# Reordering of the head-pair pipeline in the layer-0 attention loop across the scalar, vector and tensor engines

A Trainium2 kernel in raw Bass, reviewed for correctness before it was run.

## The reference

~~~python
import math
import jax, jax.numpy as jnp
from jax import lax
import numpy as np
D_MODEL = 1024
BATCH = 1
SEQ = 512
DEPTH = 2
GRID_W = 64
CTX_LEN = 256
N_EVEN = (DEPTH + 1) // 2
N_ODD = DEPTH // 2
EPS = 1e-6
NA_HEADS = 8
NA_HEAD_DIM = 64
D_A = NA_HEADS * NA_HEAD_DIM
NA_WIN_H_MAX = 8
NA_WIN_W = 16
D_B = 512
CONV_WIDTH = 31
D_IN_AB = 3 * D_A + 2 * D_B
ML_HEADS = 8
ML_QK_DIM = 64
ML_V_DIM = 128
D_CQK = ML_HEADS * ML_QK_DIM
D_CV = ML_HEADS * ML_V_DIM
ML_SHORT_CONV = 5
ML_CHUNK = 128
D_IN_C = 2 * D_CQK + 2 * D_CV + 4 * ML_HEADS
ROPE_BASE = 10000.0
D_FF = ((math.ceil(8 * D_MODEL / 3) + 255) // 256) * 256
kernel_name = 'hybrid_na_conformer_mlstm_dit_block'
def rms_norm(x, g):
    xf = x.astype(jnp.float32)
    y = xf * lax.rsqrt(jnp.mean(xf * xf, axis=-1, keepdims=True) + EPS)
    return (y * g.astype(jnp.float32)).astype(x.dtype)
def layer_norm(x, g, b):
    xf = x.astype(jnp.float32)
    mu = jnp.mean(xf, axis=-1, keepdims=True)
    var = jnp.mean(jnp.square(xf - mu), axis=-1, keepdims=True)
    y = (xf - mu) * lax.rsqrt(var + EPS)
    return (y * g.astype(jnp.float32) + b.astype(jnp.float32)).astype(x.dtype)
def modulate(x, g, shift, scale):
    return rms_norm(x, g) * (1 + scale) + shift
def depthwise_conv(x, w, b):
    width = w.shape[0]
    pad = width // 2
    y = lax.conv_general_dilated(x, w[:, None, :].astype(x.dtype), window_strides=(1,),
                                 padding=[(pad, width - 1 - pad)],
                                 dimension_numbers=('NWC', 'WIO', 'NWC'),
                                 feature_group_count=x.shape[-1])
    return y + b
def rope_1d(xa, pos):
    nf = xa.shape[-1] // 2
    inv = ROPE_BASE ** (-jnp.arange(nf, dtype=jnp.float32) / nf)
    ang = pos.astype(jnp.float32)[:, None] * inv[None, :]
    cos = jnp.cos(ang)[None, :, None, :]
    sin = jnp.sin(ang)[None, :, None, :]
    x1 = xa[..., :nf].astype(jnp.float32)
    x2 = xa[..., nf:].astype(jnp.float32)
    return jnp.concatenate([x1 * cos - x2 * sin, x1 * sin + x2 * cos], axis=-1).astype(xa.dtype)
def axial_rope(x, row_pos, col_pos):
    half = x.shape[-1] // 2
    return jnp.concatenate([rope_1d(x[..., :half], row_pos), rope_1d(x[..., half:], col_pos)], axis=-1)
def swiglu(h, w_gate, w_up, w_down):
    return (jax.nn.silu(h @ w_gate) * (h @ w_up)) @ w_down
def neighbourhood_attention(q, k, v, k_ctx, v_ctx, rpb):
    B, T, H, dh = q.shape
    rows = T // GRID_W
    win_h = min(NA_WIN_H_MAX, rows)
    n_loc = win_h * NA_WIN_W
    qg = q.reshape(B, rows, GRID_W, H, dh)
    kg = k.reshape(B, rows, GRID_W, H, dh)
    vg = v.reshape(B, rows, GRID_W, H, dh)
    col = jnp.arange(GRID_W)
    c0 = jnp.clip(col - NA_WIN_W // 2, 0, GRID_W - NA_WIN_W)
    col_idx = c0[:, None] + jnp.arange(NA_WIN_W)[None, :]
    col_rel = col_idx - col[:, None] + (NA_WIN_W - 1)
    rpb_cols = rpb[:, :, col_rel]
    def row_block(r):
        r0 = jnp.clip(r - win_h // 2, 0, rows - win_h)
        q_r = lax.dynamic_index_in_dim(qg, r, axis=1, keepdims=False)
        k_rows = lax.dynamic_slice_in_dim(kg, r0, win_h, axis=1)
        v_rows = lax.dynamic_slice_in_dim(vg, r0, win_h, axis=1)
        k_win = k_rows[:, :, col_idx]
        v_win = v_rows[:, :, col_idx]
        s_loc = jnp.einsum('bchd,bacwhd->bhcaw', q_r, k_win).astype(jnp.float32)
        row_rel = r0 + jnp.arange(win_h) - r + (NA_WIN_H_MAX - 1)
        bias = jnp.take(rpb_cols, row_rel, axis=1).transpose(0, 2, 1, 3)
        s_loc = (s_loc + bias[None].astype(jnp.float32)).reshape(B, H, GRID_W, n_loc)
        s_ctx = jnp.einsum('bchd,bnhd->bhcn', q_r, k_ctx).astype(jnp.float32)
        p = jax.nn.softmax(jnp.concatenate([s_loc, s_ctx], axis=-1), axis=-1).astype(v.dtype)
        p_loc = p[..., :n_loc].reshape(B, H, GRID_W, win_h, NA_WIN_W)
        p_ctx = p[..., n_loc:]
        return (jnp.einsum('bhcaw,bacwhd->bchd', p_loc, v_win)
                + jnp.einsum('bhcn,bnhd->bchd', p_ctx, v_ctx))
    o = lax.map(row_block, jnp.arange(rows))
    return o.transpose(1, 0, 2, 3, 4).reshape(B, T, H * dh)
def na_conv_mixer(h_lat, h_ctx, w_in, q_g, k_g, rpb, conv_w, conv_b, ln_g, ln_b, w_out, ctx_out):
    def project(h):
        B, T, _ = h.shape
        q, k, v, u, gt = jnp.split(h @ w_in, [D_A, 2 * D_A, 3 * D_A, 3 * D_A + D_B], axis=-1)
        heads = lambda a: a.reshape(B, T, NA_HEADS, NA_HEAD_DIM)
        q = rms_norm(heads(q), q_g) * NA_HEAD_DIM ** -0.5
        k = rms_norm(heads(k), k_g)
        return q, k, heads(v), u * jax.nn.sigmoid(gt)
    def conv_module(glu):
        y = depthwise_conv(glu, conv_w, conv_b)
        return jax.nn.silu(layer_norm(y, ln_g, ln_b))
    qc, kc, vc, glu_c = project(h_ctx)
    ql, kl, vl, glu_l = project(h_lat)
    att_lat = neighbourhood_attention(ql, kl, vl, kc, vc, rpb)
    out_lat = jnp.concatenate([att_lat, conv_module(glu_l)], axis=-1) @ w_out
    out_ctx = None
    if ctx_out:
        B, N = qc.shape[:2]
        s = jnp.einsum('bnhd,bmhd->bhnm', qc, kc).astype(jnp.float32)
        p = jax.nn.softmax(s, axis=-1).astype(vc.dtype)
        att_c = jnp.einsum('bhnm,bmhd->bnhd', p, vc).reshape(B, N, D_A)
        out_ctx = jnp.concatenate([att_c, conv_module(glu_c)], axis=-1) @ w_out
    return out_lat, out_ctx
def mlstm_chunkwise(q, k, v, ig, lf, state, return_h):
    B, H, T, dk = q.shape
    L = min(ML_CHUNK, T)
    nc = T // L
    def chunks(a):
        a = a.astype(jnp.float32).reshape(a.shape[:2] + (nc, L) + a.shape[3:])
        return jnp.moveaxis(a, 2, 0)
    causal = jnp.tril(jnp.ones((L, L), dtype=bool))
    def step(carry, xs):
        S, n, m = carry
        qc, kc, vc, igc, lfc = xs
        b = jnp.cumsum(lfc, axis=-1)
        b_end = b[..., -1]
        w_end = b_end[..., None] - b + igc
        m_new = jnp.maximum(b_end + m, jnp.max(w_end, axis=-1))
        decay = jnp.exp(b_end + m - m_new)
        wk = jnp.exp(w_end - m_new[..., None])
        S_new = decay[..., None, None] * S + jnp.einsum('bhl,bhlk,bhlv->bhkv', wk, kc, vc)
        n_new = decay[..., None] * n + jnp.einsum('bhl,bhlk->bhk', wk, kc)
        if not return_h:
            return (S_new, n_new, m_new), None
        g = b + m[..., None]
        dmat = jnp.where(causal, b[..., :, None] - b[..., None, :] + igc[..., None, :], -jnp.inf)
        m_q = jnp.maximum(g, jnp.max(dmat, axis=-1))
        p = jnp.exp(dmat - m_q[..., None]) * jnp.einsum('bhik,bhjk->bhij', qc, kc)
        inter = jnp.exp(g - m_q)
        num = inter[..., None] * jnp.einsum('bhik,bhkv->bhiv', qc, S) + jnp.einsum('bhij,bhjv->bhiv', p, vc)
        den = inter * jnp.einsum('bhik,bhk->bhi', qc, n) + jnp.sum(p, axis=-1)
        h = num / jnp.maximum(jnp.abs(den), jnp.exp(-m_q))[..., None]
        return (S_new, n_new, m_new), h
    carry, h = lax.scan(step, state, (chunks(q), chunks(k), chunks(v), chunks(ig), chunks(lf)))
    if return_h:
        h = jnp.moveaxis(h, 0, 2).reshape(B, H, T, -1)
    return h, carry
def mlstm_mixer(h_lat, h_ctx, w_in, conv_w, conv_b, gate_b, norm_g, w_out, row_pos, col_pos, ctx_out):
    def project(h, use_rope):
        B, T, _ = h.shape
        qk, v, o, gates = jnp.split(h @ w_in, [2 * D_CQK, 2 * D_CQK + D_CV, 2 * D_CQK + 2 * D_CV], axis=-1)
        qk = jax.nn.silu(depthwise_conv(qk, conv_w, conv_b))
        q, k = jnp.split(qk, 2, axis=-1)
        q = q.reshape(B, T, ML_HEADS, ML_QK_DIM) * ML_QK_DIM ** -0.5
        k = k.reshape(B, T, ML_HEADS, ML_QK_DIM)
        if use_rope:
            q = axial_rope(q, row_pos, col_pos)
            k = axial_rope(k, row_pos, col_pos)
        v = v.reshape(B, T, ML_HEADS, ML_V_DIM)
        heads = lambda a: jnp.transpose(a, (0, 2, 1, 3))
        g = jnp.transpose(gates.astype(jnp.float32) + gate_b.astype(jnp.float32), (0, 2, 1))
        ig_f, ig_b, fg_f, fg_b = jnp.split(g, 4, axis=1)
        return (heads(q), heads(k), heads(v), o, ig_f, ig_b,
                jax.nn.log_sigmoid(fg_f), jax.nn.log_sigmoid(fg_b))
    rev = lambda a: jnp.flip(a, axis=2)
    qc, kc, vc, oc, igf_c, igb_c, lff_c, lfb_c = project(h_ctx, False)
    ql, kl, vl, ol, igf_l, igb_l, lff_l, lfb_l = project(h_lat, True)
    B, H = ql.shape[:2]
    zero = (jnp.zeros((B, H, ML_QK_DIM, ML_V_DIM), jnp.float32),
            jnp.zeros((B, H, ML_QK_DIM), jnp.float32),
            jnp.zeros((B, H), jnp.float32))
    hcf, st_f = mlstm_chunkwise(qc, kc, vc, igf_c, lff_c, zero, ctx_out)
    hcb, st_b = mlstm_chunkwise(rev(qc), rev(kc), rev(vc), rev(igb_c), rev(lfb_c), zero, ctx_out)
    hlf, _ = mlstm_chunkwise(ql, kl, vl, igf_l, lff_l, st_f, True)
    hlb, _ = mlstm_chunkwise(rev(ql), rev(kl), rev(vl), rev(igb_l), rev(lfb_l), st_b, True)
    def finish(h, o):
        Bh, Hh, T, dv = h.shape
        h = rms_norm(jnp.transpose(h, (0, 2, 1, 3)), norm_g.reshape(Hh, dv)).reshape(Bh, T, Hh * dv)
        return (h.astype(o.dtype) * jax.nn.sigmoid(o)) @ w_out
    out_lat = finish(hlf + rev(hlb), ol)
    out_ctx = finish(hcf + rev(hcb), oc) if ctx_out else None
    return out_lat, out_ctx
def setup_inputs(seed: int = 0) -> dict:
    key = jax.random.key(seed)
    ks = iter(jax.random.split(key, 40))
    nrm = lambda shape, s: jax.random.normal(next(ks), shape, jnp.float32) * s
    D = D_MODEL
    inp = {}
    inp['x'] = nrm((BATCH, SEQ, D), 1.0)
    inp['c'] = nrm((BATCH, D), 1.0)
    inp['ctx'] = nrm((BATCH, CTX_LEN, D), 1.0)
    inp['c_ctx'] = nrm((D,), 1.0)
    inp['ada_w'] = nrm((DEPTH, D, 6 * D), 0.5 * D ** -0.5)
    inp['ada_b'] = nrm((DEPTH, 6 * D), 0.02)
    inp['norm_mix_g'] = 1.0 + nrm((DEPTH, D), 0.02)
    inp['norm_ffn_g'] = 1.0 + nrm((DEPTH, D), 0.02)
    inp['ffn_w_gate'] = nrm((DEPTH, D, D_FF), D ** -0.5)
    inp['ffn_w_up'] = nrm((DEPTH, D, D_FF), D ** -0.5)
    inp['ffn_w_down'] = nrm((DEPTH, D_FF, D), D_FF ** -0.5)
    inp['ab_w_in'] = nrm((N_EVEN, D, D_IN_AB), D ** -0.5)
    inp['na_q_norm_g'] = 1.0 + nrm((N_EVEN, NA_HEAD_DIM), 0.02)
    inp['na_k_norm_g'] = 1.0 + nrm((N_EVEN, NA_HEAD_DIM), 0.02)
    inp['na_rpb'] = nrm((N_EVEN, NA_HEADS, 2 * NA_WIN_H_MAX - 1, 2 * NA_WIN_W - 1), 0.1)
    inp['conv_w'] = nrm((N_EVEN, CONV_WIDTH, D_B), CONV_WIDTH ** -0.5)
    inp['conv_b'] = nrm((N_EVEN, D_B), 0.02)
    inp['conv_ln_g'] = 1.0 + nrm((N_EVEN, D_B), 0.02)
    inp['conv_ln_b'] = nrm((N_EVEN, D_B), 0.02)
    inp['ab_w_out'] = nrm((N_EVEN, D_A + D_B, D), (D_A + D_B) ** -0.5)
    inp['ml_w_in'] = nrm((N_ODD, D, D_IN_C), D ** -0.5)
    inp['ml_conv_w'] = nrm((N_ODD, ML_SHORT_CONV, 2 * D_CQK), ML_SHORT_CONV ** -0.5)
    inp['ml_conv_b'] = nrm((N_ODD, 2 * D_CQK), 0.02)
    inp['ml_gate_b'] = jnp.concatenate([nrm((N_ODD, 2 * ML_HEADS), 0.1),
                                        3.0 + nrm((N_ODD, 2 * ML_HEADS), 0.5)], axis=-1)
    inp['ml_norm_g'] = 1.0 + nrm((N_ODD, D_CV), 0.02)
    inp['ml_w_out'] = nrm((N_ODD, D_CV, D), D_CV ** -0.5)
    return inp
def reference(x, c, ctx, c_ctx, ada_w, ada_b, norm_mix_g, norm_ffn_g, ffn_w_gate, ffn_w_up, ffn_w_down,
              ab_w_in, na_q_norm_g, na_k_norm_g, na_rpb, conv_w, conv_b, conv_ln_g, conv_ln_b, ab_w_out,
              ml_w_in, ml_conv_w, ml_conv_b, ml_gate_b, ml_norm_g, ml_w_out):
    T = x.shape[1]
    t = jnp.arange(T)
    row_pos = t // GRID_W
    col_pos = t % GRID_W
    s_lat = jax.nn.silu(c)
    s_ctx = jax.nn.silu(c_ctx)
    for l in range(DEPTH):
        last = l == DEPTH - 1
        j = l // 2
        mod_lat = (s_lat @ ada_w[l] + ada_b[l])[:, None, :]
        mod_ctx = s_ctx @ ada_w[l] + ada_b[l]
        sh1, sc1, g1, sh2, sc2, g2 = jnp.split(mod_lat, 6, axis=-1)
        csh1, csc1, cg1, csh2, csc2, cg2 = jnp.split(mod_ctx, 6, axis=-1)
        h_lat = modulate(x, norm_mix_g[l], sh1, sc1)
        h_ctx = modulate(ctx, norm_mix_g[l], csh1, csc1)
        if l % 2 == 0:
            out_lat, out_ctx = na_conv_mixer(h_lat, h_ctx, ab_w_in[j], na_q_norm_g[j], na_k_norm_g[j], na_rpb[j],
                                             conv_w[j], conv_b[j], conv_ln_g[j], conv_ln_b[j], ab_w_out[j],
                                             not last)
        else:
            out_lat, out_ctx = mlstm_mixer(h_lat, h_ctx, ml_w_in[j], ml_conv_w[j], ml_conv_b[j], ml_gate_b[j],
                                           ml_norm_g[j], ml_w_out[j], row_pos, col_pos, not last)
        x = x + g1 * out_lat
        x = x + g2 * swiglu(modulate(x, norm_ffn_g[l], sh2, sc2), ffn_w_gate[l], ffn_w_up[l], ffn_w_down[l])
        if not last:
            ctx = ctx + cg1 * out_ctx
            ctx = ctx + cg2 * swiglu(modulate(ctx, norm_ffn_g[l], csh2, csc2),
                                     ffn_w_gate[l], ffn_w_up[l], ffn_w_down[l])
    return x
_drawn_inputs = setup_inputs
def setup_inputs(seed=0):
    import zlib
    import numpy as np
    out = dict(_drawn_inputs(seed))
    spreads = {}
    factors = {'norm_mix_g': 8.0,
     'norm_ffn_g': 6.523,
     'na_q_norm_g': 8.0,
     'na_k_norm_g': 8.0,
     'na_rpb': 8.0,
     'conv_b': 8.0,
     'conv_ln_g': 24.254,
     'conv_ln_b': 25.829,
     'ml_conv_b': 64.0,
     'ml_norm_g': 64.0}
    for name, (base, spread) in spreads.items():
        noise = np.random.default_rng([zlib.crc32(name.encode()), seed]).standard_normal(out[name].shape)
        drawn = base * np.exp(spread * noise) if base else spread * noise
        out[name] = __import__('jax').numpy.asarray(drawn.astype(out[name].dtype))
    for name, factor in factors.items():
        out[name] = (out[name] * factor).astype(out[name].dtype)
    return out
~~~

## The kernel before

This version passed the check below.

Parts that the change does not touch are left out, as marked.

~~~python
import concourse.bass as bass
from concourse import mybir
from contextlib import ExitStack
import numpy as np
D = 1024
KT = D // 128
LAT, CTX = 512, 256
T = LAT + CTX
F = 2816
FT = F // 128
GD_END = 59
GROUPS = ((0, 8), (8, 8), (16, 6))
GRID = 64
ROWS = LAT // GRID
WIN = 16
TAPS = 31
MTAPS = 5
EPS = 1e-6
BIG = 1e30
CH = LAT // 128
NC = T // 128
R_V = 0
R_AB = R_V + 4
R_O0 = R_AB + 16
R_F0 = R_O0 + 8
R_ML = R_F0 + 2 * FT + 24
R_GATE = R_ML + 16
R_O1 = R_GATE + 8
R_F1 = R_O1 + 8
NR = R_F1 + 2 * FT + 24
SM = {}
# ... lines 32 to 37 left out
NSM = _at
CN = {}
# ... lines 40 to 44 left out
NCN = _at
KB_OFF = (0, 64, 192, 320, 448)
VSLOT = {1: 0, 2: 1, 3: 2, 5: 3, 6: 4, 0: 5, 4: 6}
VPIECES = ((1, 64, 128), (2, 192, 128), (3, 320, 128), (5, 512, 128), (6, 640, 128), (0, 0, 64), (4, 448, 64))
# ... lines 49 to 55 left out
def program(nc, A, out):
    f32, f32r = mybir.dt.float32, mybir.dt.float32r
    ACT, ALU, AX = mybir.ActivationFunctionType, mybir.AluOpType, mybir.AxisListType
    ctx = ExitStack()
    with ctx:
        def sb(name, shape, dt=f32):
            return ctx.enter_context(nc.sbuf_tensor(name, shape, dt))
        def sem(name):
            return ctx.enter_context(nc.semaphore(name))
        X = sb("X", [128, KT, T])
# ... lines 66 to 75 left out
        NSCR = 11000
        scr = sb("scr", [128, NSCR])
        PS = ctx.enter_context(nc.psum_tensor("PS", [128, 8, 512], f32))
        PSf = PS[:, :, :].rearrange("p b n -> p (b n)")
        G = [PSf[:, 0:1024], PSf[:, 1024:2048]]
        x_spill = nc.dram_tensor("x_spill", (128, KT, LAT), f32, kind="Internal").ap()
# ... lines 82 to 121 left out
        BX = (0, 448, 960)
# ... lines 123 to 208 left out
        NORM_T = (T, T, T, LAT)
# ... lines 210 to 233 left out
        def _(pool):
# ... lines 235 to 262 left out
            for n in range(16):
# ... lines 264 to 268 left out
                nc.gpsimd.tensor_tensor(rsel[0:48].rearrange("p (c i) -> p c i", c=CH), row, pick, ALU.mult)\
                    .then_inc(s_rs2, 1)
        def split_hi(act, half, j, first=False):
            act.wait_ge(s_raw[j], 16 * half + 16)
            if not first:
                act.wait_ge(s_gemm, 2 * half + (j - 1))
            nc.scalar.activation(w_hi[:, j], raw[:, j].rearrange("p (k n) -> p k n", k=KT), ACT.Copy).then_inc(s_hi, 1)
        def split_lo(dve, half, j):
            dve.wait_ge(s_hi, 2 * half + (j + 1))
            nc.vector.tensor_tensor(w_lo[:, j], raw[:, j].rearrange("p (k n) -> p k n", k=KT),
                                    w_hi[:, j].bitcast(f32), ALU.subtract).then_inc(s_lo, 1)
        def product(pe, half, j, m_hi, m_lo, cols, k_tiles=KT, first=False, part=None):
            k0, k1 = part or (0, k_tiles)
            if k0 == 0:
# ... lines 283 to 292 left out
            if k1 == k_tiles:
                last.then_inc(s_gemm, 1)
        BOTH = ((0, LAT), (LAT, T))
        ONLY = ((0, LAT),)
        SSA = PSf[:, 2048:2048 + T]
        SSB = PSf[:, 3072:3072 + T]
        ADP, ADM = PSf[:, 5 * 512:5 * 512 + 32], PSf[:, 0:16]
        PB, OB = (6, 2), (7, 3)
        ADQ = PSf[:, 5 * 512:5 * 512 + 8]
        ADA_UNIT = (0, 1, 2, 3, 5, 6, 7, 8)
        LAY_COLS = (BOTH, ONLY)
        SH1, SC1, G1, SH2, SC2, G2 = (8 * i for i in range(6))
        NORM_SH = (SH1, SH2, 48 + SH1, 48 + SH2)
        NORM_SC = (SC1, SC2, 48 + SC1, 48 + SC2)
        MOD_N = (1, 5, 17, 17)
        XUP = {1: R_O0 + 8, 2: R_ML, 3: R_O1 + 8}
# ... lines 309 to 320 left out
        def transpose_v(pe, i):
# ... lines 322 to 324 left out
            for b, c, size in VPIECES:
                s = VSLOT[b]
                last = nc.tensor.transpose(PSf[0:size, 2048 + 128 * s:2176 + 128 * s], vT[:, c:c + size], ident)
            last.then_inc(s_vX, 1)
        @block.scalar
        def _(act):
# ... lines 331 to 334 left out
            def norm(w):
# ... lines 336 to 352 left out
                for k in range(KT):
# ... lines 354 to 362 left out
                    act.wait_ge(s_naf, na)
                    nc.scalar.activation(h_hi[:, k, 0:cols], nt2[:, k % 2, 0:cols], ACT.Copy).then_inc(s_nhi, 1)
            def ffn(layer):
                cols = NORM_T[2 * layer]  if layer == 0 else LAT
                R = R_F0 if layer == 0 else R_F1
                for g, (f0, nf) in enumerate(GROUPS):
                    with act.Fori(0, nf) as i:
                        half = act.snap(i + R // 2)
                        n = act.snap(i + layer * FT + f0)
                        split_hi(act, half, 1)
                        act.wait_ge(s_gemm, 2 * half + 1)
                        act.wait_ge(s_gf[1], half)
                        nc.scalar.activation(sg[:, 0:cols], G[0][:, 0:cols], ACT.Silu).then_inc(s_gf[0], 1)
                        split_hi(act, half + 1, 0)
                        act.wait_ge(s_gf[1], half + 1)
                        nc.scalar.activation(c_hi[:, bass.ds(i, 1), 0:cols].rearrange("p a n -> p (a n)"),
# ... lines 379 to 381 left out
                    with act.Fori(0, 4 - last) as i:
                        half = act.snap(i + R // 2)
                        na = act.snap(4 * i + (48 + 16 * g))
                        if layer == 0:
                            for q in range(4):
# ... lines 387 to 389 left out
                                act.dma_start(adaf[:, q], src).then_inc(s_adf[q], 16)
                        split_hi(act, half, 1)
                        split_hi(act, half + 1, 0)
                        if layer == 0:
                            act.wait_ge(s_adm, na + 4)
                            nc.scalar.activation(adr_f, PS[:, 4], ACT.Copy).then_inc(s_adr, 1)
                    if last:
                        split_hi(act, (NR - 2) // 2, 1)
                    R += 8
            def out_proj(layer):
                R = R_O0 if layer == 0 else R_O1
                with act.Fori(0, 4) as i:
                    half = act.snap(i + R // 2)
                    split_hi(act, half, 1)
                    split_hi(act, half + 1, 0)
            act.wait_ge(s_small, 16)
            act.wait_ge(s_sz, 1)
            nc.scalar.activation(sT[:, :, 0:2], sm("c", 0, 16).rearrange("p (k s) -> p k s", s=2), ACT.Silu).then_inc(s_sT, 1)
            for n in range(4):
                act.wait_ge(s_adm, 4 * n + 4)
                if n >= 2:
                    act.wait_ge(s_ads, n - 1)
                nc.scalar.activation(adr_0[:, n % 2], PS[:, 6 + n % 2], ACT.Copy).then_inc(s_adr, 1)
            act.wait_ge(s_adm, 16)
            act.wait_ge(s_eps, 1)
            norm(0)
            split_hi(act, 0, 0, first=True)
            for i in range(4):
                half, j = (R_V + i) // 2, i % 2
                split_hi(act, (i + 1) // 2, (i + 1) % 2, first=(i == 0))
                act.wait_ge(s_gemm, i + 1)
                if i:
                    act.wait_ge(s_vX, i)
                g = G[j]
                gr = g[:, 0:LAT].rearrange("p (a c) -> p a c", a=ROWS)
                nc.scalar.activation(vT[:, 0:64].rearrange("p (a c) -> p a c", a=8), gr[:, :, 0:8], ACT.Copy)
                for b in range(3):
                    nc.scalar.activation(vT[:, 64 + 128 * b:192 + 128 * b].rearrange("p (a c) -> p a c", a=8),
                                         gr[:, :, 8 + 16 * b:24 + 16 * b], ACT.Copy)
                nc.scalar.activation(vT[:, 448:512].rearrange("p (a c) -> p a c", a=8), gr[:, :, 56:64], ACT.Copy)
                nc.scalar.activation(vT[:, LAT:T], g[:, LAT:T], ACT.Copy).then_inc(s_gf[j], 1)
            for hp in range(4):
                r = R_AB + 4 * hp
                half = r // 2
                split_hi(act, half, 1)
                for x in range(2):
                    act.wait_ge(s_gemm, r + x + 1)
                    if hp:
                        act.wait_ge(s_ss, 2 * hp)
                    nc.scalar.activation(sqb[:, x], G[x][:, 0:T], ACT.Square).then_inc(s_sq, 1)
                    split_hi(act, half + 1, x)
                for x in range(2):
                    act.wait_ge(s_ss, 2 * hp + x + 1)
                    nc.scalar.activation(rsb[:, x], (SSA, SSB)[x], ACT.Ln, scale=1.0 / 64, bias=eps[:]).then_inc(s_ln, 1)
                    act.wait_ge(s_ln, 2 * hp + x + 1)
                    nc.scalar.activation(rsb[:, x], rsb[:, x], ACT.Exp, scale=-0.5).then_inc(s_rs, 1)
                act.wait_ge(s_gemm, r + 4)
                if hp:
                    act.wait_ge(s_gf[0], half)
                else:
                    act.wait_ge(s_vX, 4)
                nc.scalar.activation(sgm[:], G[1][:, 0:T], ACT.Sigmoid).then_inc(s_gf[1], 1)
                split_hi(act, half + 2, 0)
                def exponentials(u):
                    t, U = u % 6, 12 * hp + u
                    act.wait_ge(s_neg, U + 1)
                    nk = 256 + sum(b[2] for b in key_blocks(t)[2:])
                    src = Pb[:, U % 2, 0:nk] if t < 4 else PS[:, 4 + U % 2, 0:256]
                    if t >= 4 and U >= 2:
                        act.wait_ge(s_Tr, U - 1)
                    nc.scalar.activation(Pb[:, U % 2, 0:nk], src, ACT.Exp, bias=atmp[:, 2 + U % 2:3 + U % 2],
                                         accum_out=atmp[:, 4 + U % 2:5 + U % 2]).then_inc(s_E, 1)
                exponentials(0)
                for u in range(12):
                    t, U = u % 6, 12 * hp + u
                    if u == 0 and hp == 0:
                        ada_load(16)
                        ada_load(17)
                    if u - 1 in ADA_UNIT:
                        a = 16 + 8 * hp + ADA_UNIT.index(u - 1)
                        if a + 2 < 48:
                            ada_load(a + 2)
                    if u in (4, 9):
                        n = 2 * hp + (u == 9)
                        act.wait_ge(s_adm, 16 + 4 * n + 4)
                        act.wait_ge(s_ads, 4 + n)
                        nc.scalar.activation(adr_m, PS[:, 1], ACT.Copy).then_inc(s_adr, 1)
                    if u < 11:
                        exponentials(u + 1)
# ... lines 479 to 529 left out
            def qk_out(hp, x):
                r = R_ML + 4 * hp
                act.wait_ge(s_gemm, r + x + 1)
                if x == 0:
                    nc.scalar.activation(qpad[:, 2:2 + LAT], G[0][:, 0:LAT], ACT.Copy).then_inc(s_gf[0], 1)
                else:
                    nc.scalar.activation(kpad[:, 2:2 + LAT], G[1][:, 0:LAT], ACT.Copy)
                    nc.scalar.activation(kpad[:, LAT + 6:T + 6], G[1][:, LAT:T], ACT.Copy).then_inc(s_gf[1], 1)
                split_hi(act, r // 2 + 1, x)
            def rms_rstd(hp):
                sq8 = ssq[:].rearrange("p h c -> p (h c)")
# ... lines 541 to 543 left out
                nc.scalar.activation(sq8, sq8, ACT.Exp, scale=-0.5).then_inc(s_rn, 1)
            split_hi(act, R_ML // 2, 1)
            act.wait_ge(s_pad, 5)
            qk_out(0, 0)
            qk_out(0, 1)
            for hp in range(4):
# ... lines 550 to 555 left out
                for h in range(2):
                    act.wait_ge(s_gemm, r + 3 + h)
                    if 2 * hp + h:
                        act.wait_ge(s_vtp, 2 * hp + h)
                    nc.scalar.activation(vt1[:], G[h][:, 0:T], ACT.Copy).then_inc(s_gf[h], 1)
                    if h == 0 or hp < 3:
                        split_hi(act, half + 2, h)
                if hp:
                    rms_rstd(hp - 1)
                for u in range(4):
                    n, h, d, H = 4 * hp + u, u // 2, u % 2, 2 * hp + u // 2
                    E = Eb[:]
# ... lines 568 to 586 left out
            for o in range(8):
                r = R_GATE + o
                split_hi(act, (r + 1) // 2, (r + 1) % 2)
                act.wait_ge(s_gemm, r + 1)
                if o >= 2:
                    act.wait_ge(s_otmp, o - 1)
                nc.scalar.activation(Pm[:, o % 2], G[o % 2][:, 0:LAT], ACT.Sigmoid).then_inc(s_gf[o % 2], 1)
                act.wait_ge(s_otmp, o + 1)
                nc.scalar.activation(c_hi[:, o, 0:LAT], qi[:, o % 2], ACT.Copy).then_inc(s_ohi, 1)
# ... lines 596 to 606 left out
        def _(dve):
            V = nc.vector
            def norm(w):
# ... lines 610 to 616 left out
                for k in range(KT):
# ... lines 618 to 622 left out
                    dve.wait_ge(s_nhi, n + 1)
                    V.tensor_tensor(h_lo[:, k, 0:cols], nt2[:, k % 2, 0:cols], h_hi[:, k, 0:cols].bitcast(f32),
                                    ALU.subtract).then_inc(s_h, 1)
            def mod_add(a, n, src):
                b = small[:, SM["ada_b"][0]:SM["ada_b"][1]]
                V.tensor_tensor(mod[:, a:a + n], src, b[:, a:a + n, None].to_broadcast([128, n, 2]), ALU.add)\
                    .then_inc(s_mod, 1)
            def gain(w, g):
                V.scalar_tensor_tensor(out=amod[:, w], in0=mod[:, NORM_SC[w]:NORM_SC[w] + 8], scalar=1.0,
                                       in1=g[:, :, None].to_broadcast([128, 8, 2]), op0=ALU.add, op1=ALU.mult)\
                    .then_inc(s_amod, 1)
            def residual(half, j, o, gate, segs):
                dve.wait_ge(s_gemm, 2 * half + (j + 1))
                dve.wait_ge(s_gf[j], half)
                for s, a, b in segs:
# ... lines 638 to 641 left out
            def ffn(layer):
                cols = T if layer == 0 else LAT
                segs = norm_cols(2 * layer + 1) if layer == 0 else ((0, 0, LAT),)
                R = R_F0 if layer == 0 else R_F1
                for g, (f0, nf) in enumerate(GROUPS):
                    with dve.Fori(0, nf) as i:
                        half = dve.snap(i + R // 2)
                        n = dve.snap(i + layer * FT + f0)
                        split_lo(dve, half, 1)
                        split_lo(dve, half + 1, 0)
                        dve.wait_ge(s_gf[0], half + 1)
                        dve.wait_ge(s_gemm, 2 * half + 2)
                        V.tensor_tensor(ftmp[:, 0:cols], G[1][:, 0:cols], sg[:, 0:cols], ALU.mult).then_inc(s_gf[1], 1)
                        dve.wait_ge(s_hhi, n + 1)
# ... lines 656 to 660 left out
                    with dve.Fori(0, 4 - last) as i:
                        half = dve.snap(i + R // 2)
                        o = dve.snap(2 * i)
                        split_lo(dve, half, 1)
                        residual(half, 0, o, 48 * layer + G2, segs)
                        split_lo(dve, half + 1, 0)
                        residual(half, 1, o + 1, 48 * layer + G2, segs)
                        if layer == 0:
                            a = dve.snap(4 * i + (48 + 16 * g))
                            rnd = dve.snap(i + (12 + 4 * g))
                            dve.wait_ge(s_ads, rnd + 1)
                            b = small[:, SM["ada_b"][0]:SM["ada_b"][1]]
                            V.tensor_tensor(mod[:, bass.ds(a, 4)], ADQ.rearrange("p (a s) -> p a s", s=2),
                                            b[:, bass.ds(a, 4)][:, :, None].to_broadcast([128, 4, 2]), ALU.add)\
                                .then_inc(s_mod, 1)
                    if last:
                        half = (NR - 2) // 2
                        split_lo(dve, half, 1)
                        residual(half, 0, 6, 48 * layer + G2, segs)
                        residual(half, 1, 7, 48 * layer + G2, segs)
                    R += 8
            def out_proj(layer, segs):
                R = R_O0 if layer == 0 else R_O1
                with dve.Fori(0, 4) as i:
                    half = dve.snap(i + R // 2)
                    o = dve.snap(2 * i)
                    split_lo(dve, half, 1)
                    residual(half, 0, o, 48 * layer + G1, segs)
                    split_lo(dve, half + 1, 0)
                    residual(half, 1, o + 1, 48 * layer + G1, segs)
            V.memset(sT[:], 0.0).then_inc(s_sz, 1)
            V.memset(eps[:], EPS).then_inc(s_eps, 1)
            dve.wait_ge(s_small, 16)
            V.tensor_scalar(qg8[:], sm("q_g", 0), 0.125, None, ALU.mult).then_inc(s_q8, 1)
            dve.wait_ge(s_ads, 4)
            mod_add(0, 16, ADP.rearrange("p (a s) -> p a s", s=2))
            dve.wait_ge(s_mod, 1)
            gain(0, sm("mix_g", 0, 8))
            norm(0)
            split_lo(dve, 0, 0)
            for i in range(4):
                split_lo(dve, (i + 1) // 2, (i + 1) % 2)
                dve.wait_ge(s_vX, i + 1)
                V.tensor_copy(Vt[:, 0:5, 128 * i:128 * i + 128],
                              PSf[:, 2048:2048 + 640].rearrange("p (b f) -> p b f", b=5)).then_inc(s_v, 1)
# ... lines 706 to 710 left out
            def conv_steps(hp, n):
                for _ in range(n):
                    j = cs[0] - TAPS * hp
                    if j >= TAPS:
                        return
                    y, src, w = convy[:, hp], glu[:, j:j + 798], sm("conv_w", TAPS * hp + j)
                    if j:
                        dve.wait_ge(s_conv, cs[0])
                        V.scalar_tensor_tensor(out=y, in0=src, scalar=w, in1=y, op0=ALU.mult, op1=ALU.add)\
                            .then_inc(s_conv, 1)
                    else:
                        dve.wait_ge(s_gf[0], R_AB // 2 + 2 * hp + 2)
                        V.tensor_scalar(y, src, w, sm("conv_b", hp), ALU.mult, ALU.add).then_inc(s_conv, 1)
                    cs[0] += 1
            def attn_lo(hp, u):
                h, t, U = u // 6, u % 6, 12 * hp + u
                dve.wait_ge(s_ahi, U + 1)
                dst, src = attn_views(c_lo, hp, h, t, U)
                hi, _ = attn_views(c_hi, hp, h, t, U)
                V.tensor_tensor(dst, src, hi.bitcast(f32), ALU.subtract).then_inc(s_alo, 1)
            for hp in range(4):
                r = R_AB + 4 * hp
                half = r // 2
                split_lo(dve, half, 1)
                split_lo(dve, half + 1, 0)
                for x in range(2):
                    dve.wait_ge(s_rs, 2 * hp + x + 1)
                    g, rs, gn = G[x], rsb[:, x], (qg8[:], sm("k_g", 0))[x]
                    gr = g[:, 0:LAT].rearrange("p (a c) -> p a c", a=ROWS)
                    rr = rs[:, 0:LAT].rearrange("p (a c) -> p a c", a=ROWS)
                    def scale(dst, a, b):
                        return V.scalar_tensor_tensor(out=dst, in0=a, scalar=gn, in1=b, op0=ALU.mult, op1=ALU.mult)
                    if x == 0:
                        scale(qB[:, 0:LAT].rearrange("p (c a) -> p a c", a=ROWS), gr, rr)
                        scale(qB[:, LAT:T], g[:, LAT:T], rs[:, LAT:T]).then_inc(s_gf[x], 1)
                    else:
                        for b, n in enumerate((8, 16, 16, 16, 8)):
                            c0 = (0, 8, 24, 40, 56)[b]
                            scale(kB[:, KB_OFF[b]:KB_OFF[b] + 8 * n].rearrange("p (a c) -> p a c", a=ROWS),
                                  gr[:, :, c0:c0 + n], rr[:, :, c0:c0 + n])
                        scale(kB[:, LAT:T], g[:, LAT:T], rs[:, LAT:T]).then_inc(s_gf[x], 1)
                split_lo(dve, half + 1, 1)
                dve.wait_ge(s_gf[1], half + 2)
                if hp:
                    dve.wait_ge(s_conv, TAPS * hp)
                V.tensor_tensor(glu[:, 15:15 + LAT], G[0][:, 0:LAT], sgm[:, 0:LAT], ALU.mult)
                V.tensor_tensor(glu[:, 557:557 + CTX], G[0][:, LAT:T], sgm[:, LAT:T], ALU.mult).then_inc(s_gf[0], 1)
                split_lo(dve, half + 2, 0)
                def biased_max(u):
                    h, t, U = u // 6, u % 6, 12 * hp + u
                    H = 2 * hp + h
                    nk = 256 + sum(b[2] for b in key_blocks(t)[2:])
                    m, ng = atmp[:, U % 2:U % 2 + 1], atmp[:, 2 + U % 2:3 + U % 2]
                    dve.wait_ge(s_S, U + 1)
                    if t < 4:
                        dve.wait_ge(s_bx, 8 * (H + 1))
                        if U >= 2:
                            dve.wait_ge(s_Tr, U - 1)
                        kind = (0, 1, 1, 2)[t]
                        V.tensor_tensor_reduce(out=Pb[:, U % 2, 0:nk], in0=PS[:, 4 + U % 2, 0:nk],
                                               in1=bx[:, BX[kind]:BX[kind] + nk], scale=1.0, scalar=-3e38,
                                               op0=ALU.add, op1=ALU.max, accum_out=m).then_inc(s_mx, 1)
                        dve.wait_ge(s_mx, 4 * H + t + 1)
                        V.tensor_scalar(ng, m, -1.0, None, ALU.mult).then_inc(s_neg, 1)
                    else:
                        V.tensor_reduce(out=ng, in_=PS[:, 4 + U % 2, 0:nk], axis=AX.X, op=ALU.max, negate=True)\
                            .then_inc(s_neg, 1)
                biased_max(0)
                for u in range(12):
                    t, U = u % 6, 12 * hp + u
                    if u < 11:
                        biased_max(u + 1)
                    nk = 256 + sum(b[2] for b in key_blocks(t)[2:])
                    rinv = atmp[:, 6 + U % 2:7 + U % 2]
                    dve.wait_ge(s_E, U + 1)
                    V.reciprocal(rinv, atmp[:, 4 + U % 2:5 + U % 2]).then_inc(s_rr, 1)
                    dve.wait_ge(s_rr, U + 1)
                    V.tensor_scalar(Pb[:, U % 2, 0:nk], Pb[:, U % 2, 0:nk], rinv, None, ALU.mult).then_inc(s_Pn, 1)
                    conv_steps(hp, 3 if u < 7 else 2)
                    if u >= 2:
                        attn_lo(hp, u - 2)
                attn_lo(hp, 10)
                attn_lo(hp, 11)
                dve.wait_ge(s_ads, 6 + 2 * hp)
                mod_add(16 + 8 * hp, 8, ADM.rearrange("p (a s) -> p a s", s=2))
            assert cs[0] == 4 * TAPS
            dve.wait_ge(s_mod, 5)
            gain(1, sm("ffn_g", 0, 8))
            dve.wait_ge(s_lns, 1)
            for i in range(4):
                for y, m in ((convy[:, i, 0:LAT], SSA[:, 0:LAT]), (convy[:, i, 542:798], SSA[:, LAT:T])):
                    V.scalar_tensor_tensor(out=y, in0=m, scalar=-1.0 / 512, in1=y, op0=ALU.mult, op1=ALU.add)\
                        .then_inc(s_lnd, 1)
            dve.wait_ge(s_lnd, 8)
            dve.wait_ge(s_lna, 2)
            for i in range(4):
                if i >= 2:
                    dve.wait_ge(s_lna, 2 * i)
                for (a, b), y in (((0, LAT), convy[:, i, 0:LAT]), ((LAT, T), convy[:, i, 542:798])):
                    V.tensor_tensor(lnt[:, i % 2, a:b], y, lnm[:, 0, a:b], ALU.mult).then_inc(s_lnd, 1)
# ... lines 811 to 815 left out
            ffn(0)
            dve.wait_ge(s_mod, 17)
            gain(2, sm("mix_g", 8, 8))
            gain(3, sm("ffn_g", 8, 8))
# ... lines 820 to 855 left out
            ORDER = ((4, 5, 0, 1, 2, 3), (5, 4, 3, 2, 1, 0))
# ... lines 857 to 894 left out
            def finish(n):
                hp, h, d = n // 4, n % 4 // 2, n % 2
                H = 2 * hp + h
# ... lines 898 to 930 left out
            for hp in range(4):
# ... lines 932 to 970 left out
                for d in range(2):
                    if d:
                        dve.wait_ge(s_su, 2 * hp + 2)
                    for s in range(NC - 1):
# ... lines 975 to 981 left out
                        chain(i, s_st, st)
                split_lo(dve, half + 2, 0)
                if hp < 3:
                    split_lo(dve, half + 2, 1)
                if hp:
                    rms_apply(hp - 1)
                for u in range(4):
# ... lines 989 to 1005 left out
                    if u == 2 and hp < 3:
                        split_lo(dve, half + 3, 0)
                finish(4 * hp + 3)
                if hp < 3:
                    split_lo(dve, half + 3, 1)
            rms_squares(3)
            rms_apply(3)
            for o in range(8):
                r = R_GATE + o
                split_lo(dve, (r + 1) // 2, (r + 1) % 2)
                dve.wait_ge(s_hT, o + 1)
                dve.wait_ge(s_gf[o % 2], r // 2 + 1)
# ... lines 1018 to 1030 left out
        def _(pe):
            MM = nc.tensor.matmul
# ... lines 1033 to 1045 left out
            def ada_sums(adr, dst):
                for q in range(4):
                    last = MM(dst[:, 2 * q:2 * q + 2], adr[:, 128 * q:128 * q + 128], cn("fold"), start=True, stop=True)
                last.then_inc(s_ads, 1)
            def ffn(layer):
                cols = LAY_COLS[layer]
                R = R_F0 if layer == 0 else R_F1
                for g, (f0, nf) in enumerate(GROUPS):
                    with pe.Fori(0, nf) as i:
                        half = pe.snap(i + R // 2)
                        product(pe, half, 0, h_hi, h_lo, cols)
                        product(pe, half, 1, h_hi, h_lo, cols)
                    R += 2 * nf
                    pe.wait_ge(s_hid, layer * FT + f0 + nf)
                    with pe.Fori(0, 4) as i:
                        half = pe.snap(i + R // 2)
                        na = pe.snap(i + 4 * g)
                        for j in range(2):
                            product(pe, half, j, c_hi, c_lo, cols, nf)
                            if layer == 0 and j == 0:
                                pe.wait_ge(s_adr, na + 12)
# ... lines 1067 to 1069 left out
                            elif layer == 0:
                                pe.wait_ge(s_adr, na + 13)
                                pe.wait_ge(s_mod, na + 5)
                                ada_sums(adr_f, ADQ)
                    R += 8
            def out_proj(layer):
                R = R_O0 if layer == 0 else R_O1
                with pe.Fori(0, 4) as i:
                    half = pe.snap(i + R // 2)
                    for j in range(2):
                        product(pe, half, j, c_hi, c_lo, LAY_COLS[layer])
            pe.wait_ge(s_sT, 1)
            for n in range(5):
# ... lines 1083 to 1089 left out
                    pe.wait_ge(s_const, 16)
                if n:
                    pe.wait_ge(s_adr, n)
                    ada_sums(adr_0[:, (n - 1) % 2], ADP[:, 8 * (n - 1):8 * n])
            pe.wait_ge(s_mod, 1)
            norm(0)
            pe.wait_ge(s_h, 8)
            for i in range(4):
                product(pe, i // 2, i % 2, h_hi, h_lo, BOTH, first=(i < 2))
                if i:
                    transpose_v(pe, i - 1)
            transpose_v(pe, 3)
            for hp in range(4):
                r = R_AB + 4 * hp
                half = r // 2
                if hp:
                    pe.wait_ge(s_mod, hp + 1)
                product(pe, half, 0, h_hi, h_lo, BOTH)
                if hp:
                    pe.wait_ge(s_PT, 12 * hp)
                    pe.wait_ge(s_alo, 12 * hp)
                product(pe, half, 1, h_hi, h_lo, BOTH)
                for x in range(2):
                    pe.wait_ge(s_sq, 2 * hp + x + 1)
                    if x == 0:
                        if hp:
                            pe.wait_ge(s_E, 12 * hp)
                        else:
                            pe.wait_ge(s_v, 8)
                    if x == 1 and hp:
                        pe.wait_ge(s_PT, 12 * hp)
                        pe.wait_ge(s_alo, 12 * hp)
                    for a, b in BOTH:
                        last = MM((SSA, SSB)[x][:, a:b], cn("pair"), sqb[:, x, a:b], start=True, stop=True)
                    last.then_inc(s_ss, 1)
                product(pe, half + 1, 0, h_hi, h_lo, BOTH)
                product(pe, half + 1, 1, h_hi, h_lo, BOTH)
                def scores(u):
                    h, t, U = u // 6, u % 6, 12 * hp + u
                    hr = slice(64 * h, 64 * h + 64)
                    if u >= 2:
                        pe.wait_ge(s_E, U - 1)
                    q = qB[hr, 128 * t:128 * t + 128]
                    last = MM(PS[:, 4 + U % 2, 0:CTX], q, kB[hr, LAT:T], start=True, stop=True)
                    if t < 4:
                        k0, k1 = KB_OFF[t], (KB_OFF + (LAT,))[t + 2]
                        last = MM(PS[:, 4 + U % 2, 256:256 + k1 - k0], q, kB[hr, k0:k1], start=True, stop=True)
                    last.then_inc(s_S, 1)
                def attend(u):
                    h, t, U = u // 6, u % 6, 12 * hp + u
                    pe.wait_ge(s_PT, U + 1)
                    if u >= 2:
                        pe.wait_ge(s_alo, U - 1)
                    blocks = key_blocks(t)
                    for n, (b, _, size) in enumerate(blocks):
                        f = 128 * hp + 64 * h
                        last = MM(PS[64 * h:64 * h + 64, OB[U % 2], 0:128],
                                  Vt[0:size, VSLOT[b], f:f + 64], PTs[0:size, U % 2, 128 * n:128 * n + 128],
                                  start=(n == 0), stop=(n == len(blocks) - 1))
                    last.then_inc(s_O, 1)
                pe.wait_ge(s_rs, 2 * hp + 2)
                pe.wait_ge(s_gf[0], half + 1)
                pe.wait_ge(s_gf[1], half + 1)
                scores(0)
                scores(1)
                for u in range(12):
                    t, U = u % 6, 12 * hp + u
                    pe.wait_ge(s_Pn, U + 1)
                    if U >= 2:
                        pe.wait_ge(s_PT, U - 1)
                    if u == 1:
                        pe.wait_ge(s_gf[1], half + 2)
                    for n, (b, c, size) in enumerate(key_blocks(t)):
                        last = nc.tensor.transpose(PS[0:size, PB[U % 2], 128 * n:128 * n + 128], Pb[:, U % 2, c:c + size], ident)
                    last.then_inc(s_Tr, 1)
                    if u < 10:
                        scores(u + 2)
                    if u in (5, 10):
                        n = 2 * hp + (u == 10)
                        pe.wait_ge(s_adr, 5 + n)
                        ada_sums(adr_m, ADM[:, 8 * (u == 10):8 * (u == 10) + 8])
                    if u in ADA_UNIT:
                        a = 16 + 8 * hp + ADA_UNIT.index(u)
                        if u == 0:
                            pe.wait_ge(s_gf[0], half + 2)
                        pe.wait_ge(s_adl[a % 2], 16 * ((a - 16) // 2) + 16)
                        ada_row(adaw[:, a % 2], 1, a % 4)
                    if u:
                        attend(u - 1)
                attend(11)
            pe.wait_ge(s_conv, 4 * TAPS)
            pe.wait_ge(s_alo, 48)
            for i in range(4):
                y = convy[:, i]
                MM(SSA[:, 0:LAT], ones, y[:, 0:LAT], start=(i == 0), stop=(i == 3))
                last = MM(SSA[:, LAT:T], ones, y[:, 542:798], start=(i == 0), stop=(i == 3))
            last.then_inc(s_lns, 1)
            for i in range(4):
                pe.wait_ge(s_lnp, 2 * i + 2)
                for a, b in BOTH:
                    last = MM(SSB[:, a:b], ones, lnt[:, i % 2, a:b], start=(i == 0), stop=(i == 3))
                last.then_inc(s_lns, 1)
            pe.wait_ge(s_cat, 4)
            out_proj(0)
            norm(1)
            pe.wait_ge(s_h, 16)
            ffn(0)
            pe.wait_ge(s_mod, 17)
            norm(2)
            pe.wait_ge(s_h, 24)
            pe.wait_ge(s_wgl, 1)
            for c in range(NC):
                for k in range(KT):
                    for n, (x, w) in enumerate(((h_hi, wg_hi), (h_lo, wg_hi), (h_hi, wg_lo))):
                        last = MM(PS[:, 4, 32 * c:32 * c + 32], x[:, k, 128 * c:128 * c + 128], w[:, k],
                                  start=(k == 0 and n == 0), stop=(k == KT - 1 and n == 2))
# ... lines 1206 to 1226 left out
            ORDER = ((4, 5, 0, 1, 2, 3), (5, 4, 3, 2, 1, 0))
            STEP = ((2, 3, 4, 5), (5, 4, 3, 2))
            for hp in range(4):
                r = R_ML + 4 * hp
                half = r // 2
                if hp == 0:
                    product(pe, half, 0, h_hi, h_lo, ONLY)
                    product(pe, half, 1, h_hi, h_lo, BOTH)
                product(pe, half + 1, 0, h_hi, h_lo, BOTH)
                for x, (y, bank) in enumerate(((qs, 4), (ks, 5))):
                    pe.wait_ge(s_sil, 2 * hp + x + 1)
# ... lines 1238 to 1242 left out
                    MM(PS[:, bank], cn("rot"), y[:, 0:LAT], start=True, stop=True).then_inc(s_rot, 1)
                product(pe, half + 1, 1, h_hi, h_lo, BOTH)
                pe.wait_ge(s_rope, 6 * hp + 6)
                if hp:
# ... lines 1247 to 1279 left out
                for u in range(4):
                    n, h, d = 4 * hp + u, u // 2, u % 2
                    hr = slice(64 * h, 64 * h + 64)
                    if hp < 3:
                        if u == 0:
                            product(pe, half + 2, 0, h_hi, h_lo, ONLY)
                        elif u < 3:
                            product(pe, half + 2, 1, h_hi, h_lo, BOTH, part=(4 * u - 4, 4 * u))
                    if u < 3:
                        pe.wait_ge(s_ib, 4 * n + 4)
# ... lines 1290 to 1320 left out
def _chunks(w, tiles):
    K, N = w.shape
# ... lines 1323 to 1383 left out
def kernel(**inputs):
# ... lines 1385 to 1388 left out
    for name, v in _layout(inputs).items():
        a = np.ascontiguousarray(v)
        arrays[f"in_{name}"] = a
        A[name] = nc.dram_tensor(f"in_{name}", a.shape, mybir.dt.from_np(a.dtype), kind="ExternalInput").ap()
    out = nc.dram_tensor("out_x", (128, KT, LAT), mybir.dt.float32, kind="ExternalOutput").ap()
# ... lines 1394 to 1398 left out
~~~

## The change

The change overlaps the projection GEMMs of the layer-0 attention phase with the attention units. The first two score tiles and the first softmax unit start while the gate projection is still being multiplied, so the sigmoid and GLU move behind the first exponential and the first row maximum. The next pair's q projection is issued at the tail of the current pair, half before and half after the last `attend`. To allow this, the adaLN accumulation is drained at unit 11 so that banks 0 and 1 become free sooner; the next pair's second weight slot is also split one stage earlier.

~~~diff
--- before.py
+++ after.py
@@ -430,9 +430,10 @@
                 nc.scalar.activation(vT[:, LAT:T], g[:, LAT:T], ACT.Copy).then_inc(s_gf[j], 1)
             for hp in range(4):
                 r = R_AB + 4 * hp
                 half = r // 2
-                split_hi(act, half, 1)
+                if hp == 0:
+                    split_hi(act, half, 1)
                 for x in range(2):
                     act.wait_ge(s_gemm, r + x + 1)
                     if hp:
                         act.wait_ge(s_ss, 2 * hp)
@@ -442,15 +443,8 @@
                     act.wait_ge(s_ss, 2 * hp + x + 1)
                     nc.scalar.activation(rsb[:, x], (SSA, SSB)[x], ACT.Ln, scale=1.0 / 64, bias=eps[:]).then_inc(s_ln, 1)
                     act.wait_ge(s_ln, 2 * hp + x + 1)
                     nc.scalar.activation(rsb[:, x], rsb[:, x], ACT.Exp, scale=-0.5).then_inc(s_rs, 1)
-                act.wait_ge(s_gemm, r + 4)
-                if hp:
-                    act.wait_ge(s_gf[0], half)
-                else:
-                    act.wait_ge(s_vX, 4)
-                nc.scalar.activation(sgm[:], G[1][:, 0:T], ACT.Sigmoid).then_inc(s_gf[1], 1)
-                split_hi(act, half + 2, 0)
                 def exponentials(u):
                     t, U = u % 6, 12 * hp + u
                     act.wait_ge(s_neg, U + 1)
                     nk = 256 + sum(b[2] for b in key_blocks(t)[2:])
@@ -459,8 +453,17 @@
                         act.wait_ge(s_Tr, U - 1)
                     nc.scalar.activation(Pb[:, U % 2, 0:nk], src, ACT.Exp, bias=atmp[:, 2 + U % 2:3 + U % 2],
                                          accum_out=atmp[:, 4 + U % 2:5 + U % 2]).then_inc(s_E, 1)
                 exponentials(0)
+                act.wait_ge(s_gemm, r + 4)
+                if hp:
+                    act.wait_ge(s_gf[0], half)
+                else:
+                    act.wait_ge(s_vX, 4)
+                nc.scalar.activation(sgm[:], G[1][:, 0:T], ACT.Sigmoid).then_inc(s_gf[1], 1)
+                split_hi(act, half + 2, 0)
+                if hp < 3:
+                    split_hi(act, half + 2, 1)
                 for u in range(12):
                     t, U = u % 6, 12 * hp + u
                     if u == 0 and hp == 0:
                         ada_load(16)
@@ -730,9 +733,10 @@
                 V.tensor_tensor(dst, src, hi.bitcast(f32), ALU.subtract).then_inc(s_alo, 1)
             for hp in range(4):
                 r = R_AB + 4 * hp
                 half = r // 2
-                split_lo(dve, half, 1)
+                if hp == 0:
+                    split_lo(dve, half, 1)
                 split_lo(dve, half + 1, 0)
                 for x in range(2):
                     dve.wait_ge(s_rs, 2 * hp + x + 1)
                     g, rs, gn = G[x], rsb[:, x], (qg8[:], sm("k_g", 0))[x]
@@ -749,14 +753,8 @@
                             scale(kB[:, KB_OFF[b]:KB_OFF[b] + 8 * n].rearrange("p (a c) -> p a c", a=ROWS),
                                   gr[:, :, c0:c0 + n], rr[:, :, c0:c0 + n])
                         scale(kB[:, LAT:T], g[:, LAT:T], rs[:, LAT:T]).then_inc(s_gf[x], 1)
                 split_lo(dve, half + 1, 1)
-                dve.wait_ge(s_gf[1], half + 2)
-                if hp:
-                    dve.wait_ge(s_conv, TAPS * hp)
-                V.tensor_tensor(glu[:, 15:15 + LAT], G[0][:, 0:LAT], sgm[:, 0:LAT], ALU.mult)
-                V.tensor_tensor(glu[:, 557:557 + CTX], G[0][:, LAT:T], sgm[:, LAT:T], ALU.mult).then_inc(s_gf[0], 1)
-                split_lo(dve, half + 2, 0)
                 def biased_max(u):
                     h, t, U = u // 6, u % 6, 12 * hp + u
                     H = 2 * hp + h
                     nk = 256 + sum(b[2] for b in key_blocks(t)[2:])
@@ -775,8 +773,16 @@
                     else:
                         V.tensor_reduce(out=ng, in_=PS[:, 4 + U % 2, 0:nk], axis=AX.X, op=ALU.max, negate=True)\
                             .then_inc(s_neg, 1)
                 biased_max(0)
+                dve.wait_ge(s_gf[1], half + 2)
+                if hp:
+                    dve.wait_ge(s_conv, TAPS * hp)
+                V.tensor_tensor(glu[:, 15:15 + LAT], G[0][:, 0:LAT], sgm[:, 0:LAT], ALU.mult)
+                V.tensor_tensor(glu[:, 557:557 + CTX], G[0][:, LAT:T], sgm[:, LAT:T], ALU.mult).then_inc(s_gf[0], 1)
+                split_lo(dve, half + 2, 0)
+                if hp < 3:
+                    split_lo(dve, half + 2, 1)
                 for u in range(12):
                     t, U = u % 6, 12 * hp + u
                     if u < 11:
                         biased_max(u + 1)
@@ -785,15 +791,16 @@
                     dve.wait_ge(s_E, U + 1)
                     V.reciprocal(rinv, atmp[:, 4 + U % 2:5 + U % 2]).then_inc(s_rr, 1)
                     dve.wait_ge(s_rr, U + 1)
                     V.tensor_scalar(Pb[:, U % 2, 0:nk], Pb[:, U % 2, 0:nk], rinv, None, ALU.mult).then_inc(s_Pn, 1)
+                    if u == 11:
+                        dve.wait_ge(s_ads, 6 + 2 * hp)
+                        mod_add(16 + 8 * hp, 8, ADM.rearrange("p (a s) -> p a s", s=2))
                     conv_steps(hp, 3 if u < 7 else 2)
                     if u >= 2:
                         attn_lo(hp, u - 2)
                 attn_lo(hp, 10)
                 attn_lo(hp, 11)
-                dve.wait_ge(s_ads, 6 + 2 * hp)
-                mod_add(16 + 8 * hp, 8, ADM.rearrange("p (a s) -> p a s", s=2))
             assert cs[0] == 4 * TAPS
             dve.wait_ge(s_mod, 5)
             gain(1, sm("ffn_g", 0, 8))
             dve.wait_ge(s_lns, 1)
@@ -1101,11 +1108,10 @@
             transpose_v(pe, 3)
             for hp in range(4):
                 r = R_AB + 4 * hp
                 half = r // 2
-                if hp:
-                    pe.wait_ge(s_mod, hp + 1)
-                product(pe, half, 0, h_hi, h_lo, BOTH)
+                if hp == 0:
+                    product(pe, half, 0, h_hi, h_lo, BOTH)
                 if hp:
                     pe.wait_ge(s_PT, 12 * hp)
                     pe.wait_ge(s_alo, 12 * hp)
                 product(pe, half, 1, h_hi, h_lo, BOTH)
@@ -1122,9 +1128,8 @@
                     for a, b in BOTH:
                         last = MM((SSA, SSB)[x][:, a:b], cn("pair"), sqb[:, x, a:b], start=True, stop=True)
                     last.then_inc(s_ss, 1)
                 product(pe, half + 1, 0, h_hi, h_lo, BOTH)
-                product(pe, half + 1, 1, h_hi, h_lo, BOTH)
                 def scores(u):
                     h, t, U = u // 6, u % 6, 12 * hp + u
                     hr = slice(64 * h, 64 * h + 64)
                     if u >= 2:
@@ -1146,13 +1151,15 @@
                         last = MM(PS[64 * h:64 * h + 64, OB[U % 2], 0:128],
                                   Vt[0:size, VSLOT[b], f:f + 64], PTs[0:size, U % 2, 128 * n:128 * n + 128],
                                   start=(n == 0), stop=(n == len(blocks) - 1))
                     last.then_inc(s_O, 1)
+                product(pe, half + 1, 1, h_hi, h_lo, BOTH, part=(0, 3))
                 pe.wait_ge(s_rs, 2 * hp + 2)
                 pe.wait_ge(s_gf[0], half + 1)
                 pe.wait_ge(s_gf[1], half + 1)
                 scores(0)
                 scores(1)
+                product(pe, half + 1, 1, h_hi, h_lo, BOTH, part=(3, 8))
                 for u in range(12):
                     t, U = u % 6, 12 * hp + u
                     pe.wait_ge(s_Pn, U + 1)
                     if U >= 2:
@@ -1175,9 +1182,14 @@
                         pe.wait_ge(s_adl[a % 2], 16 * ((a - 16) // 2) + 16)
                         ada_row(adaw[:, a % 2], 1, a % 4)
                     if u:
                         attend(u - 1)
+                if hp < 3:
+                    pe.wait_ge(s_mod, hp + 2)
+                    product(pe, half + 2, 0, h_hi, h_lo, BOTH, part=(0, 4))
                 attend(11)
+                if hp < 3:
+                    product(pe, half + 2, 0, h_hi, h_lo, BOTH, part=(4, 8))
             pe.wait_ge(s_conv, 4 * TAPS)
             pe.wait_ge(s_alo, 48)
             for i in range(4):
                 y = convy[:, i]
~~~

## The check

The check is the build for the chip, then a run in the instruction-level simulator with its race detector on. The run must end, and the outputs must be finite and agree with the reference within bounds. The ways it can end:

A. it passes
B. a data race: two accesses to the same memory (SBUF, PSUM or DRAM) that nothing orders, a PSUM bank conflict among them
C. a semaphore race: a wait that different increments can meet, or an increment or clear that is not ordered with a wait and can change what the wait sees
D. deadlock or hang: instructions wait on each other for ever, whether the build finds the cycle, the simulator stops, or the run times out
E. NaN or inf turns up in an output or on the way
F. wrong values: finite, but they differ from the reference by more than the check allows
G. a read of memory that was never written or still holds another tile's data, or an access out of bounds
H. the build refuses the kernel: no space, an operand or instruction that the hardware rules do not allow, or a check of the builder such as low-precision accumulation
I. the chip stops the program with an error

## The review, before the run

Notation: r = 4 + 4·hp and half = 2 + 2·hp. G[0] is banks 0–1, G[1] is banks 2–3, scores use 4–5, PB is (6, 2), OB is (7, 3), and ADM is in bank 0. `ada_row` results are taken from bank 1.

**Split order.** `s_hi` and `s_lo` only mean anything if splits run in round order.
- ACT ends the V phase with (2,0). At hp=0 it runs (2,1), (3,0), (3,1), (4,0), (4,1).
- hp=1 runs (5,0), (5,1), (6,0), (6,1). hp=3 ends with (9,0), (9,1), (10,0).
- `out_proj(0)` then starts at (10,1). DVE has the same sequence, and the `hp < 3` guard prevents a duplicate.

**Early w slot 1.** `split_hi(act, half + 2, 1)` waits for `s_gemm` ≥ 2(half+2) = r+4. That is the end of the gate product, the last reader of `w_hi[:, 1]` and `w_lo[:, 1]`. The raw reload needs only `split_lo(half+1, 1)`, which DVE runs before `biased_max(0)`. The sync block is not shown.

**Cycle check at the start of a pair.**
- PE part (0,3) needs `split_lo(half+1, 1)` and the k scale. Scores need `s_rs` and both `s_gf` at half+1. All of these precede `biased_max(0)` on DVE.
- ACT's `exponentials(0)` needs only that maximum. The sigmoid then needs part (3,8), which PE reaches without any ACT or DVE result from after `scores(0)`.
- GLU needs the sigmoid. There is no cycle.

**G[1].** The accumulation stays open in banks 2–3 while scores write 4–5, so no `start` clears its bits. Unit 1's transpose into bank 2 still waits `s_gf[1], half + 2`. `s_gf[1]` is raised by DVE and then by ACT. The gate product comes after DVE's half+1 and before ACT's half+2, so the two increments are ordered.

**G[0].** `ada_row` still waits `s_gf[0], half + 2` at u == 0, so GLU has read the banks by then. Before `product(pe, half + 2, 0, …, part=(0, 4))`:
- Bank 1 was copied by ACT at u=9, and PE waited `s_adr, 5 + n` at u=10.
- Bank 0 is covered by `pe.wait_ge(s_mod, hp + 2)`. The prologue gives `s_mod` 1 and each pair adds 1, so the count is exact.
- `attend(11)` writes bank 3, away from the open group in 0–1.

**Moved mod_add.** `s_ads` is 4 after the prologue and gains 2 per pair, so 6 + 2·hp is PE's u=10 sum. Reaching it needs `attend(8)`, which needs `attn_lo(6)`, run by DVE at u=8. DVE signals `s_Pn` for u=11 before it waits, so PE reaches its own wait and `attend(11)` follows. For hp=3, `s_alo` ≥ 48 now also implies that the last `mod_add` finished.

**Scratch reuse.** The next Square into `sqb` waits for the last matmul of part (4,8), which is behind `attend(11)` on PE. Reads of `Pb` and `PTs` are therefore finished. The square can now run beside DVE's last two `attn_lo`. Those use `c_hi`, `c_lo` and banks 3 and 7. `sgm` is protected by `act.wait_ge(s_gf[0], half)`, and at hp=0 by `s_vX`.

**Softmax buffers.** `Pb` slot 0 still waits `s_Tr, U - 1`. The `atmp` slots are covered by the earlier `s_E` waits. Score banks are free after `s_rs, 2 * hp + 2`.

**Numerics.** The order of the k tiles is unchanged. The convolution still takes 7·3 + 5·2 = 31 steps per pair.

**Least trusted place.** The live ranges of `sgm` and `Pb` now overlap. `Pb[:, 0]` holds unit 0's exponentials while the sigmoid writes `sgm`; formerly GLU had consumed `sgm` before `Pb` was written. The `s_vX` wait suggests that `sgm` shares storage with `vT`, and the `scr` layout is not shown. If `sgm` also overlapped `Pb`, the result would be a race or wrong values. No shown line points to that overlap.

Chances: A 0.78, B 0.08, C 0.02, D 0.05, E 0.01, F 0.03, G 0.01, H 0.01, I 0.01.

Forecast: A

## The result

The version passed the check.

## Which parts matter

Each of these was run through the same check:

- the change without its part at lines 434 to 452 (from `split_hi(act, half, 1)`) of the kernel before: failed with a data race ("RaceCondition: Single-core race (core 0) / WRITE(scr) without proper synchronization with prior op WRITE(scr) which is Activation instruction #78, but this WRITE is only synchronized with Activation instructions through #77. / Prior Instruction I-460 : ACT Activation wait:S[v_transposed]>=4 out=[dt.float32@scr_set+10112:[[11000, 128], [1, 768]]] in=[dt.float32@PS_set+1024:[[4096, 128], [1, 768]], 0, 1, 0] func=ActivationFunctionType.Sigmoid  update:S[psum1_free]++1")
- the change without its part at lines 463 to 734 (from `for u in range(12):`) of the kernel before: deadlocked ("DeadlockException: Deadlock detected! / simulate(): machine quiescent with 29 timeline(s) still parked — deadlock: /   core 0 I-10357: parked on SemWait { wait: SyncWait { sync_type: semaphore, id: 103, ant_name: Some("w_lo_ready"), wait_mode: sem_ge_reg, wait_value: None, wait_reg: Some("SP_tmp_70") }, receive_overhead_ns: 0 }")
- the change without its part at lines 753 to 779 (from `dve.wait_ge(s_gf[1], half + 2)`) of the kernel before: deadlocked ("DeadlockException: Deadlock detected! / simulate(): machine quiescent with 26 timeline(s) still parked — deadlock: /   core 0 I-10378: parked on SemWait { wait: SyncWait { sync_type: semaphore, id: 103, ant_name: Some("w_lo_ready"), wait_mode: sem_ge_reg, wait_value: None, wait_reg: Some("SP_tmp_70") }, receive_overhead_ns: 0 }")

## Why

The change holds because the sigmoid move on ACT and the GLU move on DVE fit each other, and because the earlier q product is given free banks and split weights.

**ACT against DVE.** In the passing version DVE runs `biased_max(0)`, then waits `dve.wait_ge(s_gf[1], half + 2)`. ACT runs `exponentials(0)`, which waits `s_neg`, and only then the sigmoid that raises `s_gf[1]`. The maximum comes before the wait on DVE and the exponential comes before the sigmoid on ACT, so each wait is met by earlier work.

The run without the part at lines 753 to 779 decides this. There DVE keeps the `s_gf[1]` wait ahead of `biased_max(0)`, while ACT still has `exponentials(0)` ahead of the sigmoid. DVE waits for ACT's sigmoid and ACT waits for DVE's maximum. The run deadlocked.

The run without the part at lines 463 to 734 has no sigmoid at all. In the first pair `s_gf[1]` has two increments from the V loop and one from the k scale. It therefore stops at 3, while DVE waits for 4 after `biased_max(0)`. ACT goes on to `exponentials(1)` and needs an `s_neg` that DVE has not yet reached. That run also deadlocked. Both messages name only a wait on `w_lo_ready` held in `SP_tmp_70`. That this is the loader waiting downstream of DVE is a reading, since the sync code is left out.

**`sgm` and `Pb`.** The run without the part at lines 434 to 452 keeps the old sigmoid beside the new one. The race names as the prior write a Sigmoid of the first pair, with output at `scr_set+10112`, 768 columns wide. The second write is not named. The duplicate Sigmoid fits, because ACT waits on nothing between the two that proves the first has landed.

The same run places `sgm` at columns 10112 to 10879 of `scr`. In the passing version ACT writes `Pb[:, 0]` and then `sgm` with no wait on `s_E` between. An overlap would be an unordered pair of writes, and the detector raised none. An overlap would also put sigmoids where DVE later reads exponentials, and the outputs agreed. If the unnamed write is the duplicate Sigmoid, the run with the part left out shows that the detector does catch such pairs within ACT.

**Open PSUM groups.** The gate product stays open in banks 2–3 across `scores(0)` and `scores(1)`, which write banks 4–5. The q product stays open in banks 0–1 across `attend(11)`, which writes bank 3, because U is odd and `OB[1]` is 3. The skill's PSUM page limits what `start` clears to the bank written and the quadrants the output touches. The k order is unchanged, so the sums are too.

**The next q product.** `pe.wait_ge(s_mod, hp + 2)` is exact: one increment in the prologue and one per pair. It holds back the write to bank 0 until `mod_add` has read `ADM`. Bank 1 is covered by the `s_adr` wait at u=10.

With the `s_mod` wait ahead of `attend(11)`, `mod_add` has to leave the end of the pair. There it would follow `attn_lo(hp, 11)`, which needs the output of `attend(11)`. PE issues `attend(11)` only after its `s_mod` wait, so PE and DVE would wait for each other. Not run.

**Early weight split.** `split_hi(act, half + 2, 1)` waits for `s_gemm` ≥ 2(half+2) = r+4, the end of the gate product that last reads slot 1. The `if hp == 0` and `hp < 3` guards keep one split per round.

**Not settled.** No run leaves out the PE parts or the `mod_add` move alone. Runs with one part left out mix at least two edits each, so the guards on the splits are not tested apart.

## On a chip

No run on a chip is shown, and nothing shown measures the overlap or any time it saves. That the open groups in banks 0–1 and 2–3 survive `start` matmuls in other banks on silicon rests on the PSUM page's measured zero region, and the order between engines rests on the semaphore waits in the code.

## The review in hindsight

The forecast was right. The step that decided it was the cycle check: "ACT's `exponentials(0)` needs only that maximum. The sigmoid then needs part (3,8), which PE reaches without any ACT or DVE result from after `scores(0)`." In one deadlocked run DVE keeps the old order against it; in the other ACT's sigmoid is missing altogether.

The moved `mod_add` was also worked out with counts, down to `attend(8)` and `attn_lo(6)`. The review showed that the new position works, but not that the old one would have closed a cycle through `attend(11)`. That was readable from the diff and would have explained why the line had to move.

The place named as least trusted, an overlap of `sgm` and `Pb`, could not be closed from the lines printed then. The passing run with the race detector closes it: the two writes have no completion wait between them and were not reported, and the outputs agreed.

## What to carry to other kernels

When a producer on one engine is moved behind a step that needs another engine's result, check that the other engine gives that result before it waits for the producer, and write down for both engines which wait stands before which increment; here the sigmoid moved without the GLU deadlocked. The race detector does not seem to take program order on ACT alone as ordering two writes, as the run with both sigmoids suggests, so check each buffer that ACT writes again for a wait that proves the first write landed. When an accumulation group is split around other matmuls, list the banks and quadrants those matmuls write and check that none is a bank and quadrant the open group holds.
